# A change to a kernel

A Trainium2 kernel in raw Bass. Each change is traced through the code before it is run; then its result is given, and at the end why.

## The inputs

From the reference program:

~~~python
D_MODEL = 1024
BATCH = 1
SEQ = 512
DEPTH = 2
CHUNK = 128
RET_HEADS = 4
RET_QK_DIM = 128
RET_V_DIM = 256
RET_QK_WIDTH = RET_HEADS * RET_QK_DIM
RET_V_WIDTH = RET_HEADS * RET_V_DIM
GMLP_GROUPS = 4
GMLP_WIDTH = D_MODEL
GMLP_GROUP_DIM = GMLP_WIDTH // GMLP_GROUPS
POOL_WINDOWS = (2, 4, 8, 16)
POOL_GROUPS = 4
POOL_WIDTH = D_MODEL
POOL_GROUP_DIM = POOL_WIDTH // POOL_GROUPS
N_BRANCH = 3
BRANCH_WIDTH = D_MODEL
D_FF = 4 * D_MODEL
N_MOD = 6
ROPE_BASE = 10000.0
EPS = 1e-6
SPLITS = (RET_QK_WIDTH, RET_QK_WIDTH, RET_V_WIDTH, RET_V_WIDTH,
          GMLP_WIDTH, GMLP_WIDTH, POOL_WIDTH, N_BRANCH * D_MODEL)
D_IN = 2 * RET_QK_WIDTH + 2 * RET_V_WIDTH + 2 * GMLP_WIDTH + POOL_WIDTH + N_BRANCH * D_MODEL
N_A_LAYERS = DEPTH // 2
N_B_LAYERS = DEPTH - N_A_LAYERS
A_HEADS = 16
A_HEAD_DIM = D_MODEL // A_HEADS
A_QKV_WIDTH = 3 * A_HEADS * A_HEAD_DIM
Q_BLOCK = 128
B_GROUPS = ((128, 1), (512, 4), (2048, 16))
B_N_GROUPS = len(B_GROUPS)
B_HEADS_PER_GROUP = 8
def setup_inputs(seed=0):
    out = dict(first_inputs(seed))
    for name, value in second_inputs(seed + 1).items():
        if name != "x":
            out[name + "_2"] = value
    return out
def setup_inputs(seed=0):
    import zlib
    import numpy as np
    out = dict(_drawn_inputs(seed))
    spreads = {}
    factors = {'norm1': 4.821,
     'norm2': 3.449,
     'bs_gmlp': 2.72,
     'vnorm_gmlp': 8.0,
     'b_pool': 29.19,
     'kv_norm_g_2': 3.232,
     'ffn_conv_b_2': 2.869}
    for name, (base, spread) in spreads.items():
        noise = np.random.default_rng([zlib.crc32(name.encode()), seed]).standard_normal(out[name].shape)
        drawn = base * np.exp(spread * noise) if base else spread * noise
        out[name] = __import__('jax').numpy.asarray(drawn.astype(out[name].dtype))
    for name, factor in factors.items():
        out[name] = (out[name] * factor).astype(out[name].dtype)
    return out
~~~

## The kernel

This version passes the check below. Parts that the changes do not touch are left out, as marked.

~~~python
from contextlib import ExitStack, contextmanager
import numpy as np
import concourse.bass as bass
from concourse import mybir
F32 = mybir.dt.float32
F32R = mybir.dt.float32r
I32 = mybir.dt.int32
ACT = mybir.ActivationFunctionType
ALU = mybir.AluOpType
AX = mybir.AxisListType
P = 128
S = 512
D = 1024
KT = D // P
# ... lines 15 to 22 left out
RING = 4
# ... lines 24 to 43 left out
W_KV, W_MIX, W_FFN, W_FIN, W_FIN1, W_CW, W_CB, W_BF, W_ALL = 0, 8, 24, 40, 48, 56, 56 + 264, 56 + 352, 56 + 368
# ... lines 45 to 68 left out
def build(nc, stream, first, xT, cvec, pos, consts, decay, tables, vec1, ws, bs, vec2, wf, outT):
    with ExitStack() as ctx:
        def sb(name, shape, dt=F32):
            return ctx.enter_context(nc.sbuf_tensor(name, shape, dt))
        def sem(name):
            return ctx.enter_context(nc.semaphore(name))
# ... lines 75 to 84 left out
        with nc.sbuf_tensor("halved", [P, 3 * KT, S], F32R) as halved:
            pass
        act3 = sb("act3", [P, 3 * KT, S])
        halfB, halfA, halfM = halved[:, KT:2 * KT], halved[:, 0:KT], halved[:, 2 * KT:3 * KT]
        A, B, M = act3[:, 0:KT], act3[:, KT:2 * KT], act3[:, 2 * KT:3 * KT]
# ... lines 90 to 98 left out
        v2 = sb("v2", [P, W_ALL])
# ... lines 100 to 120 left out
        Mf = act3[:, 2 * KT:3 * KT].rearrange("p k s -> p (k s)")
# ... lines 122 to 129 left out
        sumH, sumL, root_sq = halved[:, 4], halved[:, 5], act3[:, 7]
        meanF = meanR[:].bitcast(F32)
        root_y = yF[:, 14 * S:16 * S].rearrange("p (a s) -> p a s", a=2)
# ... lines 133 to 139 left out
        out_A = lambda p: (act3[:, 17], act3[:, 16]) if p % 2 else (yF[:, S:2 * S], tab[:, 2560:3072])
# ... lines 141 to 157 left out
            at = (7 - p % 2 + KT * hp) * S
            return hF[:, at:at + S - P]
        score_bank = lambda h, j: (6, 7, 4 if h < 2 else 1, 6)[j]
        ROW_UNITS = ((0, 1), (2,), (3,))
        N_ROW_UNITS = A_HEADS // 2 * len(ROW_UNITS)
        row_cols = lambda it: slice(P, 3 * P) if it == 1 else slice(0, (it + 1) * P)
        A_BLOCKS = [(j, hp) for j in range(TT) for hp in range(2)]
        a_bank = lambda p, hp, j: 7 if p == j == 0 and hp else 3 * hp + min(j, 2)
        a_col = lambda j: 256 if j == 3 else 0
        wfraw = tab[:, 1792:1920]
        lf = tab[:, 1280:1664].rearrange("p (a b) -> p a b", a=6)
        distT, distR = dist[:, 0:S], dist[:, S:2 * S]
        def block_B(p, g, j):
            n = 12 * p + 4 * g + j
            return hF[:, n * 192:(n + 1) * 192] if n < 42 else st[:].rearrange("p a s -> p (a s)")[
                :, (n - 42) * 192:(n - 41) * 192]
        def values_into_B(first, n, g, j):
            v = block_B(first, g, j)
            return bass.AP(v.tensor, v.offset, [v.ap[0], (12 * 192, n), (128, 2), (1, 64)])
        def hi_B(n):
            return tabR[:, n] if n < 4 else scrR[:, (n - 4) * S:(n - 3) * S]
        def bias_B(hp, half):
            if hp and not half:
                return scr[:, 2 * S:2 * S + 256]
            at = 1152 + 512 * hp + 256 * (half - hp)
            return stF[:, at:at + 256]
        b_width = lambda u: S - P if u == 1 else S
        b_bank = lambda U: 2 * ((U + 1) % 2) if U else 4
        def probs_B(u, hp):
            at = (2 * u + hp) % 4 * S + (P if u == 1 else 0)
            return (tab if u >= 2 else yF)[:, at:at + b_width(u)]
        def summed_B(p, hp):
            at = (4 + 2 * (p % 2) + hp) * S
            return yF[:, at:at + S]
# ... lines 192 to 198 stand in the diff
        by_residue = lambda a: a.rearrange("p (b r) -> p r b", r=4)
        c_all = pb[:, 6:8]
        def first_at(n):
            if n < 8:
                return yF[:, n * TILE:(n + 1) * TILE]
            return act3[:, KT + 2 * (n - 8):KT + 2 * (n - 8) + 2].rearrange("p a s -> p (a s)")
        wfHL = scrR[:, 2 * S:2 * S + KT * 32].rearrange("p (k n) -> p k n", k=KT)
        midH, midL = halved[:, KT:2 * KT], halved[:, 2 * KT:3 * KT]
        gain2 = sb("gain2", [P, 8])
        stat2 = sb("stat2", [P, 16])
        r_first, r_resid = stat2[:, 0:4], stat2[:, 8:12]
        r_tok = stat[:, 8:12]
        mcol = sb("mcol", [P, 64])
        negc = sb("negc", [P, 64])
        landed = [sem(f"landed{s}") for s in range(RING)]
        first_in = [sem(f"first_in{n}") for n in range(N_FIRST)]
        shift_full = sem("shift_full")
        hi_ready = sem("hi_ready")
        lo_ready = sem("lo_ready")
        tile_done = sem("tile_done")
        half_full = sem("half_full")
        token_full = sem("token_full")
        bank_free = sem("bank_free")
        st_free = sem("st_free")
        setup_in = sem("setup_in")
        pos_in = sem("pos_in")
        vec_in = sem("vec_in")
        tab_in = sem("tab_in")
        ws_ready = sem("ws_ready")
        layer_done = sem("layer_done")
        c_act = sem("c_act")
        r_turned = sem("r_turned")
        c_in = sem("c_in")
        x_in = [sem(f"x_in{n}") for n in range(4)]
# ... lines 233 to 291 left out
        sT_summed = sem("sT_summed")
        sT_full = sem("sT_full")
        sT_exp = sem("sT_exp")
        sT_masked = sem("sT_masked")
        pv_full = sem("pv_full")
        pv_out = sem("pv_out")
        dist_in = sem("dist_in")
        b_hi = sem("b_hi")
        b_bias = sem("b_bias")
        b_row_full = sem("b_row_full")
        b_row_max = sem("b_row_max")
        b_max_full = sem("b_max_full")
        b_max = sem("b_max")
        b_max_row = sem("b_max_row")
        bT_full = sem("bT_full")
        bT_biased = sem("bT_biased")
        bT_exp = sem("bT_exp")
        b_pv_full = sem("b_pv_full")
        b_summed = sem("b_summed")
        b_total = sem("b_total")
        b_product = sem("b_product")
        b_y_hi = sem("b_y_hi")
        b_pv_out = sem("b_pv_out")
        second_mean = sem("second_mean")
        kv_rounded = sem("kv_rounded")
        r_copied = sem("r_copied")
        resid_full = sem("resid_full")
        resid_ready = sem("resid_ready")
        t_ready = sem("t_ready")
        u_ready = sem("u_ready")
        c_ready = sem("c_ready")
        product = sem("product")
        product_hi = sem("product_hi")
        conv_done = sem("conv_done")
# ... lines 326 to 331 stand in the diff
        b_row_bank = lambda c: 4 if c % 2 else 6
        B_MAX_AT = 40
        B_FIRST_AT = 46
        B_OPERANDS_AT = (0, 2, 5, 7)
        @block.sync
        def _(sp):
            freed = Count()
            def into_ring(n):
                sp.wait_ge(lo_ready, freed.next())
                sp.dma_start(raw[:, n % RING], stream[n]).then_inc(landed[n % RING], 16)
            def into_place(a, b):
                for m in range(a, b):
                    sp.dma_start(first_at(m), first[m]).then_inc(first_in[m], 16)
            sp.dma_start(cs[:, 0], cvec).then_inc(c_in, 16)
            sp.dma_start(scr[:, 0:S].bitcast(I32), pos).then_inc(pos_in, 16)
            sp.dma_start(cst[:, C_EDGE:C_ALL], consts[:, C_EDGE:C_ALL]).then_inc(freq_in, 16)
            sp.dma_start(cst[:, 0:C_FOLD], consts[:, 0:C_FOLD]).then_inc(setup_in, 16)
            for n in range(4):
                sp.dma_start(x[:, 2 * n:2 * n + 2], xT[:, 2 * n:2 * n + 2]).then_inc(x_in[n], 16)
            into_place(0, 3)
            into_ring(0)
            into_place(3, 4)
            into_ring(1)
            into_place(4, 6)
            into_ring(2)
            into_place(6, 8)
            into_ring(3)
            into_place(8, N_FIRST)
            sp.dma_start(cst[:, C_FOLD:C_EDGE], consts[:, C_FOLD:C_EDGE]).then_inc(fold_in, 16)
            early = 3 * RING
            for n in range(RING, early):
                into_ring(n)
                if n == early - 4:
                    sp.dma_start(tab[:, 0:2048], decay).then_inc(dec_in, 16)
            with repeat(sp, (TILES - early) // RING, {freed: RING}) as i:
                for s in range(RING):
                    sp.wait_ge(lo_ready, freed.next())
                    sp.dma_start(raw[:, s], stream[bass.ds(i * RING + (early + s), 1)].rearrange("a p c -> (a p) c")
# ... lines 370 to 376 stand in the diff
        def _(pool):
            pool.dma_start(v1[:], vec1).then_inc(vec1_in, 16)
            pool.dma_start(v2[:], vec2).then_inc(vec_in, 16)
            banks, layers, vecs, sq, osq, osr, lr = Count(4), Count(), Count(), Count(), Count(), Count(), Count()
            def sum_squares():
                pool.wait_ge(squared, sq.next())
                for k in range(1, KT - 2):
                    pool.wait_ge(squared, sq.next())
                    pool.tensor_tensor(A[:, 0], A[:, 0], A[:, k], ALU.add)
                    pool.drain()
                for k, c, full in ((KT - 2, HALF[0], 1), (KT - 2, HALF[1], 0), (KT - 1, HALF[1], 1)):
                    pool.wait_ge(squared, sq.next(2 if k == KT - 2 and not full else 1))
                    pool.tensor_tensor(A[:, 0, c], A[:, 0, c], A[:, k, c], ALU.add)
                    ins = pool.drain()
                    if full:
                        ins.then_inc(sq_sum, 1)
            def sum_last():
                pool.wait_ge(squared, sq.next())
                for k in range(1, KT - 3):
                    pool.wait_ge(squared, sq.next())
                    pool.tensor_tensor(A[:, 0], A[:, 0], A[:, k], ALU.add)
                    pool.drain()
                for half, c in enumerate(HALF):
                    for k in (KT - 3,) if half else (KT - 3, KT - 2):
                        pool.wait_ge(squared, sq.next(2 if half else 1))
                        pool.tensor_tensor(A[:, 0, c], A[:, 0, c], A[:, k, c], ALU.add)
                        ins = pool.drain()
                    ins.then_inc(sq_sum, 1)
            def sum_all(double=False, split=False):
                for k in range(KT):
                    pool.wait_ge(squared, sq.next(2 if double else 1))
                    if k:
                        pool.tensor_tensor(A[:, 0], A[:, 0], A[:, k], ALU.add)
                        if double:
                            pool.tensor_tensor(B[:, 0], B[:, 0], B[:, k], ALU.add)
                        pool.drain()
                if split:
                    pool.sem_inc(late_added, 1)
# ... lines 415 to 417 left out
                pool.sem_inc(sq_sum, 1)
# ... lines 419 to 427 left out
            for l in range(LAYERS):
# ... lines 429 to 432 left out
                pool.sem_inc(ws_seen, 1)
# ... lines 434 to 476 left out
            pool.wait_ge(bank_free, banks.next(12))
            for p in range(B_PAIRS):
                if p:
                    pool.wait_ge(b_row_max, 4 * p)
                for hp in range(2):
                    for g, (half, at) in enumerate(((0, 0), (1, 0), (1, P))):
                        w = 256 if g == 0 else P
                        h = C_SLOPE + 8 * g + 2 * p + hp
                        pool.tensor_scalar(bias_B(hp, half)[:, at:at + w],
                                           distR[:, half * 256 + at:half * 256 + at + w],
                                           cst[:, h:h + 1], None, ALU.mult)
                pool.drain().then_inc(b_bias, 1)
            pool.wait_ge(bT_exp, 1)
            pool.memset(yF[:, 2 * S:4 * S].rearrange("p (h s) -> p h s", h=2)[:, :, 0:P], 0.0)
            pool.drain()
            for p in range(B_PAIRS):
                if p >= 2:
                    pool.wait_ge(b_total, p - 1)
                for u in (1, 2):
                    for hp in range(2):
                        pool.wait_ge(bT_exp, 2 * (4 * p + u) + hp + 1)
                        total = summed_B(p, hp)
                        if u == 1:
                            first, second = (yF[:, (2 * n + hp) * S:(2 * n + hp + 1) * S] for n in range(2))
                            pool.tensor_tensor(total, first, second, ALU.add)
                        else:
                            natural = total.rearrange("p (b r) -> p b r", r=4)
                            part = probs_B(u, hp).rearrange("p (r b) -> p b r", r=4)
                            pool.tensor_tensor(natural, natural, part, ALU.add)
                        pool.drain().then_inc(b_summed, 1)
                if p >= 2:
                    pool.wait_ge(b_y_hi, p - 1)
                    pool.tensor_tensor(yBL[:, p - 2], out_B(p - 2)[1], yBH[:, p - 2].bitcast(F32), ALU.subtract)
                    pool.drain().then_inc(y_ready, 1)
# ... lines 511 to 516 stand in the diff
            h_k, y_k, half_k = Count(), Count(), Count()
            sq, rope, sc, vn, mix = (Count() for _ in range(5))
            qs = Count()
            on, ss, rs, squares, rounded = Count(1), Count(), Count(), Count(), Count()
            pe.sem_inc(tile_done, 4)
            pe.sem_inc(o_full, 1)
            def three(out, whi, wlo, ahi, alo, first, last):
                pe.matmul(out, whi, ahi, start=first, stop=False)
                pe.matmul(out, whi, alo, start=False, stop=False)
                return pe.matmul(out, wlo, ahi, start=False, stop=last)
            def tile_T(s, aH, aL, ks=KT, ready=None, ada=False, between={}):
                pe.wait_ge(lo_ready, tiles.next(5 if ada and s == 3 else 1))
                pe.wait_ge(bank_free, banks.next())
                for k in range(ks):
                    if k in between:
                        between[k]()
                    if ready is not None:
                        pe.wait_ge(ready[0], ready[1] + k + 1)
                    w = slice(k * P, (k + 1) * P)
                    ins = three(pb[:, s], hi[:, s, w], lo[:, s, w], aH[:, k], aL[:, k], k == 0, k == ks - 1)
                ins.then_inc(tile_done, 1)
            def first_T(aH, aL, ready, ks=KT, between={}):
                for k in range(ks):
                    if k in between:
                        between[k]()
                    w = slice(k * P, (k + 1) * P)
                    if ready[0] is h_ready:
                        pe.wait_ge(h_rounded, rounded.next())
                    else:
                        pe.wait_ge(ready[0], ready[1] + k + 1)
                    for s in range(3):
                        if k == 0:
                            pe.wait_ge(lo_ready, tiles.next())
                            pe.wait_ge(bank_free, banks.next())
                        pe.matmul(pb[:, s], hi[:, s, w], aH[:, k], start=k == 0, stop=False)
# ... lines 552 to 749 left out
            def last_tiles_halved(aH, aL):
                for s in (2, 3):
                    pe.wait_ge(lo_ready, tiles.next())
                    pe.wait_ge(bank_free, banks.next())
                    half_tile(s, s, aH, aL, HALF[0]).then_inc(half_full, 1)
                half_tile(2, 6, aH, aL, HALF[1], {3: lambda: half_sums(0)}).then_inc(tile_done, 1)
                half_spread(0)
                half_tile(3, 7, aH, aL, HALF[1]).then_inc(tile_done, 1)
            def final_mean(half):
                pe.wait_ge(sq_sum, ss.next())
                for k in (0, KT - 2, KT - 1) if half else (0, KT - 1):
                    if k:
                        pe.wait_ge(squared, squares.next((2 if k == KT - 2 else 1) if half else KT))
                    ins = pe.matmul(pb[:, 4 + half, HALF[0]], meanF.to_broadcast([P, P]), A[:, k, HALF[half]],
                                    start=k == 0, stop=k == KT - 1)
                ins.then_inc(summed, 1)
            def final_tiles(aH, aL, ks):
                for s in (1, 2, 3):
                    pe.wait_ge(lo_ready, tiles.next())
                    pe.wait_ge(bank_free, banks.next())
                    half_tile(s, s, aH, aL, HALF[0], ks=ks).then_inc(half_full, 1)
                pe.wait_ge(bank_free, banks.value(-1))
                half_tile(1, 0, aH, aL, HALF[1], {3: lambda: final_mean(0)}, ks).then_inc(tile_done, 1)
                half_tile(2, 6, aH, aL, HALF[1], ks=ks).then_inc(tile_done, 1)
                half_tile(3, 7, aH, aL, HALF[1], ks=ks).then_inc(tile_done, 1)
            def first_tiles_halved(h0):
                for half, c in enumerate(HALF):
# ... lines 777 to 833 left out
            for l in range(LAYERS):
# ... lines 835 to 843 left out
                v_tok = act3[:, KT:2 * KT].rearrange("p (j a) s -> p j (a s)", j=TT)
# ... lines 845 to 1015 left out
            for g in range(2):
                for s in range(RING):
                    pe.wait_ge(lo_ready, tiles.next())
                    for t in range(TT):
# ... lines 1020 to 1029 left out
                        elif s == RING - 1:
# ... lines 1031 to 1037 left out
                        if t % 2:
# ... lines 1039 to 1044 left out
                            elif u == N_ROW_UNITS + 2:
                                row_maxima()
            def scores_A(p):
# ... lines 1048 to 1061 left out
                for j in range(TT):
# ... lines 1063 to 1066 left out
                    elif j < 2:
# ... lines 1068 to 1073 left out
            def values_A(p):
# ... lines 1075 to 1077 left out
                elif p:
# ... lines 1079 to 1143 left out
            def scores_B(U):
                p, u = U // 4, U % 4
                g, w, at = max(0, u - 1), b_width(u), b_bank(U)
                q, k = act3[:, 4 * g + p], act3[:, 12 + 4 * g + p]
                if U in (1, 2):
                    pe.wait_ge(bank_free, banks.value(-2 * U))
                elif U:
# ... lines 1151 to 1185 left out
            for g in range(3):
                for s in range(RING):
                    pe.wait_ge(lo_ready, tiles.next())
                    for t in range(TT):
# ... lines 1190 to 1199 left out
                        elif s == RING - 1:
# ... lines 1201 to 1244 left out
        def _(act):
# ... lines 1246 to 1249 left out
            act.sem_inc(bank_free, 4)
            def tick(s, static=None, ada=False):
# ... lines 1252 to 1259 left out
                act.activation(hi[:, s], raw[:, s], ACT.Copy).then_inc(hi_ready, 1)
# ... lines 1261 to 1267 left out
            def to_st(s, scale=1.0, bias=0.0, func=ACT.Identity, bank=None):
                act.wait_ge(st_free, stf.next())
                b = s if bank is None else bank
                act.activation(st[:, s:s + 1], pb[:, b:b + 1], func, bias=bias, scale=scale).then_inc(bank_free, 1)
            def tiles_T(n, drain, uses_st=True, last=False, peel=False, ada=False, x_steps={}):
                def body(i, first=False):
                    for s in range(RING):
# ... lines 1275 to 1278 left out
                        elif s or not first:
# ... lines 1280 to 1303 left out
            def square(k):
                act.activation(act3[:, at(k)], x[:, at(k)], ACT.Square).then_inc(squared, 1)
            def root(a=0, b=4):
                act.wait_ge(summed, sums.next())
                act.activation(stat[:, 8 + a:8 + b], pb[:, 4, a:b], ACT.Sqrt, bias=epsc, scale=1.0 / D).then_inc(rooted, 1)
            xa, hs = Count(), Count()
            def to_x_halved(shift, peel=False):
# ... lines 1311 to 1313 left out
                def rounded(half, k):
                    c = HALF[half]
# ... lines 1316 to 1323 left out
                square_of(KT - 2, HALF[0])
                square_of(KT - 1, HALF[0])
                root(0, 2)
                tick(3)
                square_of(KT - 2, HALF[1])
                for k in range(4):
                    rounded(0, k)
                square_of(KT - 1, HALF[1])
# ... lines 1332 to 1341 left out
            def to_late(dst, gain, double=False, second=None):
                def work(k):
                    act.wait_ge(x_added, xa.next())
                    act.activation(dst[:, k], x[:, k], ACT.Identity, bias=0.0, scale=gain[:, k:k + 1]).then_inc(h_rounded, 1)
                    square(k)
                    if double:
                        act.activation(B[:, k], x[:, k], ACT.Square, scale=v2[:, W_FIN1 + k:W_FIN1 + k + 1]).then_inc(squared, 1)
                    if second is not None:
                        act.activation(yH[:, k], x[:, k], ACT.Identity, bias=0.0, scale=second[:, k:k + 1]
# ... lines 1351 to 1353 left out
            def wide_rows():
                tick(0)
                act.wait_ge(late_added, la.next())
                act.activation(sumH, A[:, 0], ACT.Copy).then_inc(late_rounded, 1)
                act.wait_ge(summed, sums.next())
                act.activation(rows, pb[:, 5], ACT.Abs_reciprocal_sqrt, bias=epsc, scale=-2.0)
# ... lines 1360 to 1370 left out
            def late_rows(double=False):
# ... lines 1372 to 1377 left out
                act.activation(rows, pb[:, 5], ACT.Copy).then_inc(r_copied, 1)
            def round_h(shift=None, tick_at=None):
                for k in range(KT):
                    if k == tick_at:
                        tick(0)
                    act.wait_ge(h_scaled, hs.next())
                    act.activation(hH[:, k], st[:, k % 4], ACT.Identity, bias=0.0 if shift is None else shift[:, k:k + 1]
                                   ).then_inc(h_rounded, 1)
            act.wait_ge(c_in, 16)
            act.activation(cs[:, 1], cs[:, 0], ACT.Silu).then_inc(c_act, 1)
            for k in range(KT):
                if k % 2 == 0:
                    act.wait_ge(x_in[k // 2], 16)
                square(k)
            act.wait_ge(freq_in, 16)
            act.activation(cs[:, 2, 0:1], epsc, ACT.Sqrt)
            act.wait_ge(trig_arg, 1)
            act.activation(cosT, sinT, ACT.Abs)
            root()
            def first_hi(s):
                split.next()
                act.wait_ge(landed[s], land[s].next(16))
                act.activation(hi[:, s], raw[:, s], ACT.Copy).then_inc(hi_ready, 1)
            first_hi(0)
            for k in range(KT):
                act.wait_ge(xr_ready, k + 1)
                act.wait_ge(mod_ready, k + 1)
                scale, shift = geff[:, k:k + 1], mod[:, k:k + 1]
                act.activation(hH[:, k], A[:, k], ACT.Identity, bias=shift, scale=scale).then_inc(h_rounded, 1)
                if k == KT - 1:
                    continue
                if k >= 4:
                    act.wait_ge(h_pool, k - 3)
                act.activation(st[:, k % 4], A[:, k], ACT.Identity, bias=shift, scale=scale)
                act.drain().then_inc(h_full, 1)
                if k < RING - 1:
# ... lines 1414 to 1419 stand in the diff
                def drain(i, s):
                    to_st(s, func=ACT.Identity if s % 2 else ACT.Sigmoid)
                tiles_T(16, drain, ada=ada)
            of, means, oa = Count(1), Count(), Count()
            for l in range(LAYERS):
                def drain_to(first, func):
                    def drain(i, s):
                        act.activation(act3[:, at(i * RING + s + first), :], pb[:, s:s + 1], func
                                       ).then_inc(bank_free, 1)
                    return drain
                def drain_tok(first, func):
                    def drain(i, t):
                        act.activation(act3[:, bass.ds(i + first + 2 * t, 1), :], pb[:, t:t + 1], func
                                       ).then_inc(bank_free, 1)
                    return drain
                tiles_T(8, lambda i, s: None, uses_st=False, peel=True)
                tiles_N(2, drain_tok(8, ACT.Copy))
                def head_out(h):
                    for e in range(2):
                        o = pb[:, 2 + 2 * (h % 2) + e]
                        act.wait_ge(o_full, of.next())
                        act.activation(A[:, h + 4 * e], o, ACT.Copy)
                        act.activation(Osq[h % 2][:, e * S:(e + 1) * S], o, ACT.Square, scale=R_V ** -0.5
                                       ).then_inc(osq_ready, 1)
                def root_of(h):
                    act.wait_ge(summed, sums.next())
                    if h >= 2:
                        act.wait_ge(o_normed, 1 + 8 * l + 2 * (h - 1))
                    act.activation(r_head(h), pb[:, mean_bank(h)], ACT.Abs_reciprocal_sqrt, bias=epsc)
                    act.drain()
                    act.activation(rr_head(h), r_head(h), ACT.Square).then_inc(rooted, 1)
                def rounded_sum(h):
                    act.wait_ge(osq_added, oa.next())
                    act.activation(sqH(h), Osq[h % 2][:, 0:S], ACT.Copy).then_inc(osq_rounded, 1)
# ... lines 1454 to 1472 left out
                for n in range(KT):
# ... lines 1474 to 1477 left out
                    act.activation(A[:, n], pb[:, s], ACT.Copy).then_inc(bank_free, 1)
                pairs()
                for g in range(4):
                    tick(g)
                    act.wait_ge(tile_done, done.next())
                    for e in range(2):
                        n = 2 * g + e
                        to_st(n % 4, scale=v1[:, span(l * V_ALL + (V_PS + n), 1)], bias=bpps[:, n:n + 1])
# ... lines 1486 to 1498 left out
            def conv_ffn(layer):
                wide_rows()
                first = 0
                for j, n in enumerate(SLABS):
# ... lines 1503 to 1508 left out
                    for i in range(2 * n):
# ... lines 1510 to 1516 left out
                        w, b = (v2[:, a + layer * k * UP + ch:a + layer * k * UP + ch + 1] for a, k in (
                            (W_CW + 2 * UP, 3), (W_CB, 1)))
                        act.wait_ge(u_ready, us.next())
                        act.activation(A[:, s], st[:, s], ACT.Identity, scale=w, bias=b).then_inc(c_ready, 1)
                        if i % 2 == 0 and m:
                            act.wait_ge(product, pr.next())
                            act.activation(midH[:, m - 1], A[:, 2 * (m - 1) % RING], ACT.Copy).then_inc(product_hi, 1)
# ... lines 1524 to 1529 left out
            def split_hi(first):
                for n in range(8):
# ... lines 1532 to 1536 left out
                    act.activation(halved[:, first + n], st[:, s], ACT.Copy).then_inc(qk_hi, 1)
            split_hi(0)
            act.wait_ge(f_full, 1)
            act.activation(zT[0:32], pb[0:32, 4], ACT.Copy).then_inc(zT_ready, 1)
# ... lines 1541 to 1543 left out
            act.activation(lf[:, 2], lf[:, 1], ACT.Exp, scale=-1.0)
# ... lines 1545 to 1548 left out
            for g in range(2):
                for s in range(RING):
                    tick(s)
                if g:
                    act.wait_ge(max_full, 1)
                    for a in (0, 64):
                        act.activation(mRow[a:a + 16], pb[0:16, 7], ACT.Copy, scale=-1.0).then_inc(max_row, 1)
                    done.next(RING)
                for t in range(2 if g else TT):
# ... lines 1558 to 1562 left out
                    act.activation(values_into(4 * g, 4, t), src, ACT.Identity, bias=0.0, scale=r_tok[:, t:t + 1])
# ... lines 1564 to 1572 left out
            def values_out_A(p):
# ... lines 1574 to 1577 left out
                act.activation(o, pb[:, pv_bank(p, 0)], ACT.Copy).then_inc(pv_out, 1)
                act.wait_ge(pv_full, 2 * p + 2)
                act.activation(l, pb[:, pv_bank(p, 1)], ACT.Copy).then_inc(pv_out, 1)
# ... lines 1581 to 1586 left out
            late_tiles(to_late(yH, v2[:, W_FFN:W_FFN + 8]), ACT.Abs_reciprocal_sqrt)
            conv_ffn(0)
            late_tiles(to_late(hH, v2[:, W_MIX + 8:W_MIX + 16], second=v2[:, W_KV:W_KV + 8]))
            late_rows()
            act.activation(scr[:, S:2 * S].rearrange("p (r b) -> p r b", r=4), by_residue(pb[:, 5]), ACT.Copy
                           ).then_inc(r_turned, 1)
            tiles_T(24, lambda i, s: None, uses_st=False, peel=True)
            def max_rows():
                act.wait_ge(b_max, 1)
                for a in (0, 64):
                    act.activation(cRow[a:a + 8], pb[0:8, 6], ACT.Copy, scale=-1.0).then_inc(b_max_row, 1)
                    act.activation(mRow[a:a + 8].rearrange("p (r b) -> p r b", r=4), by_residue(pb[0:8, 6]), ACT.Copy,
                                   scale=-1.0).then_inc(b_max_row, 1)
            def operands(p):
# ... lines 1601 to 1605 left out
                for n in range(6):
                    act.activation(hi_B(n), act3[:, 12 * (n // 3) + 4 * (n % 3) + p], ACT.Copy)
                act.drain().then_inc(b_hi, 1)
            for g in range(3):
# ... lines 1610 to 1616 left out
                for t in range(TT):
# ... lines 1618 to 1620 left out
                    act.activation(values_into_B(0, 3, g, t), src[:, 0:3], ACT.Identity, bias=0.0, scale=r)
                    act.activation(values_into_B(3, 1, g, t), src[:, 3:4], ACT.Identity, bias=0.0, scale=r)
# ... lines 1623 to 1634 left out
            def values_out_B(p):
# ... lines 1636 to 1638 left out
                act.activation(out_B(p)[0], pb[:, 4 + 2 * (p % 2)], ACT.Copy).then_inc(b_pv_out, 2)
            def total_out_B(p):
                act.wait_ge(b_total, p + 1)
                act.activation(out_B(p)[1], pb[:, 5 + 2 * (p % 2)], ACT.Copy).then_inc(b_pv_out, 2)
            def rounded_B(p):
                act.wait_ge(b_product, p + 1)
                act.activation(yBH[:, p], out_B(p)[1], ACT.Copy).then_inc(b_y_hi, 1)
            for U in range(B_UNITS):
                exps_B(U)
                if U >= 5 and U % 4 == 1:
                    values_out_B(U // 4 - 1)
                    total_out_B(U // 4 - 1)
                    if U >= 9:
                        rounded_B(U // 4 - 2)
            values_out_B(B_PAIRS - 1)
            total_out_B(B_PAIRS - 1)
            act.activation(cs[:, 2, 0:1], epsc, ACT.Abs_reciprocal_sqrt)
            work = to_late(yH, v2[:, W_FFN + 8:W_FFN + 16])
            tick(0)
            for s in range(RING):
                done.next()
                if s + 1 < RING:
                    tick(s + 1)
                for n in (2 * s, 2 * s + 1):
                    work(n)
            conv_ffn(1)
            def final_square(k, c):
                act.wait_ge(x_added, xa.next())
                act.activation(A[:, k, c], x[:, k, c], ACT.Square).then_inc(squared, 1)
            def final_root(half):
                c = HALF[half]
                act.wait_ge(summed, sums.next())
                act.activation(root_y[:, 0, c], pb[:, 4 + half, HALF[0]], ACT.Abs_reciprocal_sqrt, bias=epsc, scale=-2.0)
                act.drain()
                act.activation(root_y[:, 1, c], root_y[:, 0, c], ACT.Square).then_inc(rooted, 1)
            act.activation(cs[:, 2, 0:1], epsc, ACT.Abs_reciprocal_sqrt)
            for n in range(KT - 3):
                tick(n % RING, TILES - KT + n)
                if n:
                    final_square(n - 1, slice(0, S))
            final_square(KT - 4, slice(0, S))
            for half, c in enumerate(HALF):
# ... lines 1681 to 1686 stand in the diff
            land = [Count() for _ in range(RING)]
            lands = lambda n: {c: 16 * n for c in land}
            done = Count(4)
            ring = {split: RING, drained: RING, done: RING, **lands(1)}
            dve.sem_inc(lo_ready, 4)
            dve.sem_inc(st_free, 4)
            dve.sem_inc(o_normed, 1)
            def ada_sum(s, m):
                w = raw[:, s].rearrange("p (a e) -> p a e", a=2)
                dve.tensor_tensor_reduce(w, w, c_all, 1.0, 0.0, ALU.mult, ALU.add, m).then_inc(lo_ready, 1)
            four = stat[:, 0:4]
            def take(i, m):
                dve.drain()
                dve.tensor_copy(mod[:, bass.ds(i * RING + m, RING)], four)
                dve.drain()
            def tick(s, static=None, ada=None, width=TILE):
                s = (s + AHEAD) % RING
                if static is not None and static + AHEAD >= TILES:
                    return
                at_land = land[s].next(16)
                if ada is not None:
                    dve.wait_ge(landed[s], at_land)
                    ada_sum(s, ada)
                    return
                dve.wait_ge(hi_ready, split.next())
                dve.tensor_tensor(lo[:, s, 0:width], raw[:, s, 0:width], hi[:, s, 0:width].bitcast(F32), ALU.subtract
                                  ).then_inc(lo_ready, 1)
            rf = Count()
            def bodies(n, body, last=False, steps=None):
                if last:
                    for i in range(n):
                        body(i)
                else:
                    with repeat(dve, n, steps or ring) as i:
# ... lines 1721 to 1724 left out
            def tiles_T(n, work, last=False, peel=False, ada=None, from_bank=False):
                def body(i, first=False):
                    for s in range(RING):
# ... lines 1728 to 1734 left out
                        elif s or not first:
# ... lines 1736 to 1739 left out
                        elif from_bank:
# ... lines 1741 to 1766 left out
            def newton(bank, y, v, t, scale):
                dve.wait_ge(rooted, roots.next())
                if scale is None:
                    v = bank
                else:
                    dve.tensor_scalar(v, bank, scale, EPS, ALU.mult, ALU.add)
# ... lines 1773 to 1804 left out
            def kv_rest(k):
                g = W_KV + k
                dve.wait_ge(kv_rounded, kvs.next())
                dve.scalar_tensor_tensor(yL[:, k], x[:, k], v2[:, g:g + 1], yH[:, k].bitcast(F32), ALU.mult,
# ... lines 1809 to 1825 left out
            def rstd():
                newton(pb[:, 4, 0:4], stat[:, 8:12], stat[:, 12:16], stat[:, 4:8], 1.0 / D)
                dve.sem_inc(rs_ready, 1)
            def add_halved(gate, gain, shift, peel=False):
# ... lines 1830 to 1832 left out
                def rstd_of(half):
                    a, b = 2 * half, 2 * half + 2
                    newton(pb[:, 4, a:b], stat[:, 8 + a:8 + b], stat[:, 12 + a:12 + b], stat[:, 4 + a:4 + b], 1.0 / D)
                    dve.sem_inc(rs_ready, 1)
                def scaled(half, k):
                    c = HALF[half]
                    dve.scalar_tensor_tensor(st[:, k % 4, c], x[:, k, c], gain[:, k:k + 1], pb[:, 5 + half, HALF[0]],
                                             ALU.mult, ALU.mult).then_inc(h_scaled, 1)
                def rest(half, k):
                    c = HALF[half]
# ... lines 1843 to 1852 left out
                for n in (KT - 2, KT - 1):
                    dve.wait_ge(half_full, halves_in.next())
                    add(n, n % RING, HALF[0]).then_inc(bank_free, 1)
# ... lines 1856 to 1858 left out
                add(KT - 2, 6, HALF[1])
# ... lines 1860 to 1864 left out
                for k in range(KT):
                    if k == 2:
                        dve.wait_ge(tile_done, done.next())
                        add(KT - 1, 7, HALF[1])
# ... lines 1869 to 1896 left out
            dve.sem_inc(mix_free, 2)
# ... lines 1898 to 1917 left out
            dve.sem_inc(layer_done, 1)
# ... lines 1919 to 1925 left out
            dve.sem_inc(half_squares, 1)
# ... lines 1927 to 1929 left out
            dve.sem_inc(half_squares, 1)
# ... lines 1931 to 1991 left out
            def merge(i, s, first):
# ... lines 1993 to 1996 left out
                if first:
                    dve.tensor_tensor(act3[:, n], g, b, ALU.mult)
                else:
                    dve.tensor_tensor(b, g, b, ALU.mult)
                    dve.drain()
                    dve.tensor_tensor(act3[:, n], act3[:, n], b, ALU.add)
# ... lines 2003 to 2019 left out
            for l in range(LAYERS):
# ... lines 2021 to 2031 left out
                for n in range(2 * R_HEADS):
                    if l and n:
                        tick(n % RING)
                    elif l == 0 and n + 1 < 2 * R_HEADS:
# ... lines 2036 to 2069 left out
                def y_ret(i, s):
                    o = act3[:, bass.ds(i * 2 + 4 * (s % 2) + s // 2, 1), :]
# ... lines 2072 to 2075 left out
                    dve.sem_inc(st_free, 1)
                tiles_T(8, y_ret)
                dve.wait_ge(c_spread, l + 2)
                dve.sem_inc(c_seen, 1)
# ... lines 2080 to 2083 left out
                for t in range(TT):
                    vt = act3[:, 8 + 2 * t:10 + 2 * t].rearrange("p a s -> p (a s)")
# ... lines 2086 to 2100 left out
                for t in range(TT):
                    vt = act3[:, 8 + 2 * t:10 + 2 * t].rearrange("p a s -> p (a s)")
# ... lines 2103 to 2145 left out
                for g in range(4):
                    tick(g, width=TILE if g else S)
                    done.next()
                    for e in range(2):
# ... lines 2150 to 2152 left out
                        dve.sem_inc(st_free, 1)
                def last_branch(i, s):
                    if s % 2:
# ... lines 2156 to 2158 left out
                        dve.tensor_tensor(b, M[:, n], b, ALU.add)
# ... lines 2160 to 2164 left out
                        dve.sem_inc(st_free, 2)
# ... lines 2166 to 2169 left out
                def hidden(i, s):
# ... lines 2171 to 2175 left out
                        dve.sem_inc(st_free, 1)
# ... lines 2177 to 2180 left out
                if l < LAYERS - 1:
                    first_vectors(l + 1)
                    add_halved(40, geff, mod[:, 0:8])
                    dve.sem_inc(layer_done, 1)
                else:
                    dve.tensor_tensor(gain2[:], v2[:, W_FIN1:W_FIN1 + 8], v2[:, W_MIX:W_MIX + 8], ALU.mult)
                    dve.drain().then_inc(gain_ready, 1)
                    late_tiles(lambda k: late_rest(k, hH, hL, gain2), gate=40)
                    dve.sem_inc(layer_done, 1)
            gt, cr, ph = Count(), Count(), Count()
            def conv_ffn(layer):
# ... lines 2192 to 2197 left out
                for j, n in enumerate(SLABS):
# ... lines 2199 to 2204 left out
                    for i in range(2 * n):
# ... lines 2206 to 2221 left out
                        w = [v2[:, a:a + 1] for a in (W_CW + (layer * 3 + k) * UP + ch for k in range(2))]
# ... lines 2223 to 2257 left out
            def tiles_split(scale, hi_at, dst):
# ... lines 2259 to 2261 left out
                for n in range(8):
# ... lines 2263 to 2267 left out
                    dve.scalar_tensor_tensor(st[:, s], pb[:, s], scale, rows, ALU.mult, ALU.mult).then_inc(bank_free, 1)
# ... lines 2269 to 2271 left out
                    if hi_at == 0:
                        dve.scalar_tensor_tensor(x[:, n], x[:, n], v2[:, W_FIN1 + n:W_FIN1 + n + 1], pb[:, 6], ALU.mult,
# ... lines 2274 to 2278 left out
            for t in range(TT):
                dve.scalar_tensor_tensor(lf[:, 0, t * 16:(t + 1) * 16], pb[:, 7, t * 16:(t + 1) * 16], r_tok[:, t:t + 1],
                                         v2[:, W_BF:W_BF + 16], ALU.mult, ALU.add)
# ... lines 2282 to 2328 left out
            dve.sem_inc(bank_free, 2)
# ... lines 2330 to 2337 left out
            late_tiles(lambda k: late_rest(k, yH, yL, v2[:, W_FFN:W_FFN + 8]))
            conv_ffn(0)
            late_tiles(lambda k: late_rest(k, hH, hL, v2[:, W_MIX + 8:W_MIX + 16]))
# ... lines 2341 to 2343 left out
            for n in range(24):
                s, scale = n % RING, 0.125 if n < 12 else 1.0
# ... lines 2346 to 2349 left out
                if n % 12 < 4:
                    dve.scalar_tensor_tensor(act3[:, n], pb[:, s], scale, rows, ALU.mult, ALU.mult).then_inc(bank_free, 1)
                else:
                    dve.scalar_tensor_tensor(act3[:, n].rearrange("p (r b) -> p r b", r=4), by_residue(pb[:, s]), scale,
# ... lines 2354 to 2425 left out
            for s in range(RING):
# ... lines 2427 to 2429 left out
                    dve.tensor_tensor(x[:, n], pb[:, n], x[:, n], ALU.add).then_inc(bank_free, 1)
                    dve.drain().then_inc(x_added, 1)
                if s + 1 < RING:
                    tick(s + 1)
                for n in ((), (0, 1), (), range(2, KT))[s]:
                    late_rest(n, yH, yL, v2[:, W_FFN + 8:W_FFN + 16])
            tick(0)
            conv_ffn(1)
            def last_add(n, bank, c):
                ins = dve.tensor_tensor(x[:, n, c], pb[:, bank, c], x[:, n, c], ALU.add)
                dve.drain().then_inc(x_added, 1)
                return ins
            def final_rstd(half):
                r, rr = root_y[:, 0, HALF[half]], root_y[:, 1, HALF[half]]
                dve.wait_ge(rooted, roots.next())
                dve.scalar_tensor_tensor(rr, pb[:, 4 + half, HALF[0]], -0.5 * EPS, rr, ALU.add, ALU.mult)
                dve.drain()
                dve.scalar_tensor_tensor(rr, rr, 1.5, r, ALU.add, ALU.mult)
                dve.drain()
            def scaled_out(half, a, b):
                c = HALF[half]
                for k in range(a, b):
                    dve.scalar_tensor_tensor(act3[:, k, c], x[:, k, c], v2[:, W_FIN + k:W_FIN + k + 1], root_y[:, 1, c],
                                             ALU.mult, ALU.mult).then_inc(out_ready, 1)
            for n in range(KT - 3):
                tick(n % RING, TILES - KT + n)
                dve.wait_ge(tile_done, done.next())
                last_add(n, n % RING, slice(0, S)).then_inc(bank_free, 1)
            for n in (KT - 3, KT - 2, KT - 1):
                dve.wait_ge(half_full, halves_in.next())
                last_add(n, n % RING, HALF[0])
            final_rstd(0)
            for n, bank, a, b in ((KT - 3, 0, 0, 3), (KT - 2, 6, 3, 5), (KT - 1, 7, 5, KT)):
                dve.wait_ge(tile_done, done.next())
# ... lines 2464 to 2470 stand in the diff
    i, j = np.arange(P)[:, None], np.arange(P)[None]
    c[:, C_ID:C_ID + P] = i == j
    c[:, C_FOLD:C_FOLD + 16] = i % 16 == np.arange(16)[None]
    c[:, C_ONES:C_ONES + P] = 1
    c[:, C_CAUSAL:C_CAUSAL + P] = np.where(j > i, f(NEG), f(0))
    for g in range(4):
        w = 2 ** (g + 1)
        c[:, C_EDGE + 16 * g:C_EDGE + 16 * g + 16] = w / np.minimum(np.arange(1, 17), w)
    half = P // 2
    freq = f(10000.0) ** (-np.arange(half, dtype=f) / f(half))
    c[:, C_FREQ] = np.concatenate([freq, freq])
    c[:, C_SIGN] = np.where(np.arange(P) < half, 1, -1)
    c[:, C_EPS] = EPS
    c[:, C_HALFPI] = np.pi / 2
    c[:, C_SLOPE:C_SLOPE + 24] = np.exp2(-8.0 * np.arange(1, 25) / 24)
    log_gamma = np.log1p(-np.power(2.0, -5.0 - np.arange(R_HEADS)))
    rel = np.arange(S)[None] - i
    decay = np.stack([np.where(rel >= 0, np.exp(lg * np.maximum(rel, 0)), 0) for lg in log_gamma], 1).astype(f)
    t = np.zeros((P, 3 * S), f)
    q, b = np.arange(P)[None] - i, np.arange(256)[None] - P
    t[:, 0:P] = np.where(q >= 0, -q, NEG)
    t[:, P:2 * P] = np.where(q <= 0, -q - P, NEG)
    t[:, 2 * P:3 * P] = np.where(q >= 0, -4 * q, NEG)
    t[:, 3 * P:4 * P] = np.where((q >= 0) & (q % 4 == 0), -4 * q, NEG)
    t[:, S:S + 256] = np.where((i >= b) & (i - b <= P), b - i, NEG)
    t[:, S + 256:S + 384] = np.where(q <= 0, 4 * q, NEG)
    t[:, S + 384:S + 512] = np.where((q <= 0) & (q % 4 == 0), 4 * q, NEG)
    t[:, 2 * S:3 * S] = np.arange(S)[None] >= i
    return c, decay.reshape(P, 2048), t
def tiles_t(w):
    k, c = w.shape
    t = w.reshape(k // P, P, c // P, P).transpose(2, 1, 0, 3).reshape(c // P, P, k)
    return np.pad(t, ((0, 0), (0, 0), (0, TILE - k))) if k < TILE else t
def tiles_n(w):
# ... lines 2505 to 2572 left out
~~~

## The check

Each version is built for the chip and then run in the instruction-level simulator with its race detector on. The run must end, and the outputs must be finite and agree with the reference within bounds. A version can fail by a data race, a semaphore race, a deadlock, NaN or inf, wrong values, a read of memory that it has not written, or a refusal by the build. The simulator fills memory that was never written with NaN and refuses most reads of bytes that still belong to an earlier tile.

## Change 1, to the kernel above

~~~diff
--- before.py
+++ after.py
@@ -192,7 +192,8 @@
         def out_B(p):
             at = 8 + 2 * (p % 2)
             return yF[:, at * S:(at + 1) * S], yF[:, (at + 1) * S:(at + 2) * S]
-        OUTS = [(0, n, 2) for n in range(0, KT, 2)] + [(1, n, 2) for n in range(0, KT - 2, 2)] + [(1, KT - 2, 1), (1, KT - 1, 1)]
+        POOL_OUTS = 2
+        OUTS = [(0, n, 2) for n in range(0, KT, 2)] + [(1, n, 2) for n in (2, 0, 4)] + [(1, KT - 2, 1), (1, KT - 1, 1)]
         HALF = (slice(0, S // 2), slice(S // 2, S))
         B_PAIRS, B_UNITS = 4, 16
         yBH, yBL = halved[:, 12:16], halved[:, 16:20]
@@ -326,6 +327,9 @@
         gated = sem("gated")
         gain_ready = sem("gain_ready")
         out_ready = sem("out_ready")
+        out_gained = sem("out_gained")
+        out_rstd = sem("out_rstd")
+        out_pool = sem("out_pool")
         out_done = sem("out_done")
         block = ctx.enter_context(nc.Block())
         B_ITEMS_AT = {4 + 10 * p + c: (p, c) for p in range(B_PAIRS) for c in (0, 2)}
@@ -370,7 +374,10 @@
                                  ).then_inc(landed[s], 16)
             for half, n, size in OUTS:
                 c = HALF[half]
-                sp.wait_ge(out_ready, KT * half + n + size)
+                if half and n < POOL_OUTS:
+                    sp.wait_ge(out_pool, POOL_OUTS)
+                else:
+                    sp.wait_ge(out_ready, KT * half + n + size - POOL_OUTS * half)
                 sp.dma_start(outT[:, n:n + size, c], act3[:, n:n + size, c]).then_inc(out_done, 16)
             sp.wait_ge(out_done, 16 * len(OUTS))
         @block.gpsimd
@@ -511,6 +518,11 @@
             banks.next(12)
             sum_all(split=True)
             sum_last()
+            c = HALF[1]
+            pool.wait_ge(out_gained, POOL_OUTS)
+            pool.wait_ge(out_rstd, 1)
+            for k in range(POOL_OUTS):
+                pool.tensor_tensor(act3[:, k, c], M[:, k, c], root_y[:, 1, c], ALU.mult).then_inc(out_pool, 1)
         @block.tensor
         def _(pe):
             tiles, banks = Count(4), Count()
@@ -1414,6 +1426,7 @@
                     first_hi(k + 1)
                 elif k == RING - 1:
                     act.activation(sinT, sinT, ACT.Sin).then_inc(trig, 1)
+                elif k == RING:
                     act.activation(cosT, cosT, ACT.Sin, scale=-1.0, bias=cst[:, C_HALFPI:C_HALFPI + 1]
                                    ).then_inc(trig, 1)
             def pairs(ada=False):
@@ -1681,6 +1694,10 @@
                 for k in (KT - 3, KT - 2, KT - 1):
                     final_square(k, c)
                 final_root(half)
+                if half == 0:
+                    for k in range(POOL_OUTS):
+                        act.activation(M[:, k, HALF[1]], x[:, k, HALF[1]], ACT.Copy, scale=v2[:, W_FIN + k:W_FIN + k + 1]
+                                       ).then_inc(out_gained, 1)
         @block.vector
         def _(dve):
             split, drained = Count(), Count(4)
@@ -2464,7 +2481,8 @@
                 last_add(n, bank, HALF[1])
                 scaled_out(0, a, b)
             final_rstd(1)
-            scaled_out(1, 0, KT)
+            dve.sem_inc(out_rstd, 1)
+            scaled_out(1, POOL_OUTS, KT)
 def constants():
     f = np.float32
     c = np.zeros((P, C_ALL), f)
~~~

### Trace

1. Hunks in diff order.
   - `OUTS`: the second-half stores become n = 2, 0, 4, then 6 and 7 singly. `POOL_OUTS = 2` is new.
   - Three semaphores are new: `out_gained`, `out_rstd`, `out_pool`.
   - The SP store loop: stores with half 1 and n < 2 wait on `out_pool`; the other half-1 counts on `out_ready` drop by 2.
   - The Pool tail: two `tensor_tensor` products read `M[:, k, c]` and `root_y[:, 1, c]` and write `act3[:, k, c]`, for k = 0, 1 and c = `HALF[1]`.
   - The ACT first pass: the cosine `Sin` moves from k = 3 to k = 4.
   - The ACT tail: after `final_root(0)`, two `Copy` activations scale `x[:, k, HALF[1]]` into `M[:, k, HALF[1]]`.
   - The DVE tail: `out_rstd` is incremented and `scaled_out(1, 2, KT)` replaces `scaled_out(1, 0, KT)`.

2. Store counts. Do the thresholds match the increments? The half-0 `scaled_out` calls cover 0..3, 3..5 and 5..8, giving `out_ready` = 8. Half 1 then adds k = 2..7, reaching 14. Thresholds for half 1: n = 2 gives 8+2+2-2 = 10, after k = 2, 3. n = 4 gives 12, n = 6 gives 13, n = 7 gives 14. For n = 0 SP waits for `out_pool` 2, which the two Pool products supply. `OUTS` has 4+3+2 = 9 entries, the old 4+3+2 as well, so the final `16 * len(OUTS)` is met. The counts agree.

3. Does Pool read `root_y[:, 1, HALF[1]]` too early? `final_rstd(1)` ends in `dve.drain()`, and `dve.sem_inc(out_rstd, 1)` follows that drain. Pool waits for 1. The old square value that ACT wrote there is overwritten by DVE before the increment. Closed by the drain.

4. Does Pool overwrite `act3[:, 0:2, HALF[1]]`, which is `A[:, 0:2]`, while squares are still needed? PE reads `A[:, 0, HALF[1]]` in `final_mean(1)`; its last matmul increments `summed`; ACT's `final_root(1)` waits for that and increments `rooted`; DVE waits for `rooted` before `out_rstd`. Pool's own reads in `sum_last` are followed by `pool.drain()`. That chain orders the write after all those readers. DVE now leaves k = 0, 1 of half 1 alone, so no second writer exists. All operands of the product are SBUF, as GpSimd requires.

5. Are ACT's reads of `x[:, 0:2, HALF[1]]` final? For n < KT-3 = 5, `last_add(n, n % RING, slice(0, S))` adds the whole row and increments `x_added` on the drain. ACT runs `final_square(0)` through `final_square(4)`, each after `x_added`, before the new loop. Later `last_add` calls touch rows 5..7 only. `v2[:, W_FIN + k]` was loaded through `vec_in` at the start and `v2` columns are used long before by ACT. The reads are sound.

6. The cosine move. Sine still runs at k = 3 and cosine at k = 4, on one in-order queue, so `trig` counts 1 then 2 in the same meaning. Iteration 4 does not `continue` (only k = 7 does). Could the extra wait `h_pool` ≥ 1 in front of the cosine form a cycle? The consumers of `trig` stand in left-out lines; nothing printed makes `h_pool`, `xr_ready` or `mod_ready` depend on the second `trig`. No fault is shown.

7. Who else owns the bytes of `M[:, 0:2]`? The allocation reads `with nc.sbuf_tensor("halved", [P, 3 * KT, S], F32R) as halved: pass`, which releases the space at once, and the next line is `act3 = sb("act3", [P, 3 * KT, S])`. Both are [128, 24, 512] of 4-byte elements, so `halved` and `act3` lie on the same bytes. `M = act3[:, 16:24]`, and `midH, midL = halved[:, KT:2 * KT], halved[:, 2 * KT:3 * KT]`, so `midL = halved[:, 16:24]`. Hence `M[:, 0]` is `midL[:, 0]` and `M[:, 1]` is `midL[:, 1]`, byte for byte: slots 16 and 17, 2 KiB each per partition.

8. Is `midL` dead when ACT writes? It is the low half of the FFN hidden activations: ACT writes `midH[:, m - 1]` under `product_hi`, and `midL` is its companion. PE's `final_tiles(aH, aL, ks)` multiplies the last weight tiles by such a pair; the call itself is left out, but the pair named for the FFN is `midH, midL`, and `three` reads the low operand through `pe.matmul(out, whi, alo, ...)`. For any `ks` of at least 2, chunks k = 0 and 1 are read, columns `HALF[1]`, in each second-half tile.

9. Where do the writes fall against these reads? The PE order is: half-0 tiles s = 1, 2, 3; then `half_tile(1, 0, aH, aL, HALF[1], {3: lambda: final_mean(0)}, ks)`; then `half_tile(2, 6, aH, aL, HALF[1], ks=ks)`; then `half_tile(3, 7, aH, aL, HALF[1], ks=ks)`. The mean of half 0 is issued inside the first of the three, as the entry keyed 3. Its last matmul increments `summed`. ACT's `final_root(0)` waits for exactly this, issues two activations, and then runs the new copies into `M[:, 0, HALF[1]]` and `M[:, 1, HALF[1]]`.

10. Does anything hold ACT back until tiles 2 and 3 are done? Between `final_root(0)` and the new activations there is no wait at all. The `x_added` waits for half 1, which do follow `tile_done`, come in the next iteration's `final_square` calls, after the copies. The other semaphores seen by ACT here (`squared`, `rooted`, `out_gained`) are increments. PE in turn waits in tiles 2 and 3 on nothing that ACT's copies raise: `out_gained` is awaited by Pool only. So the writes to slots 16 and 17, columns 256..511, and the PE reads of the same bytes for chunks 0 and 1 of tiles 2 and 3 have no edge in either direction.

11. How wide is the overlap? After `summed`, PE still has the rest of tile 1 plus two whole half tiles, each with three matmuls per chunk of 256 columns, while ACT needs two activations before the first copy. The Trainium skill's overview says that engines run in parallel and synchronize only through semaphores, and calls unsynchronized access to the same memory a real hazard. A low operand replaced by scaled `x` values would also spoil output rows 6 and 7, yet the missing order is there on every schedule.

12. Remaining place: ACT `Copy` with a per-partition `scale`. The activation-table page of the Trainium skill allows scale as a per-partition pointer for any function, with Copy getting its own operand handling by the back end; an illegality is not shown.

13. Weighing. Store counts, the Pool product, the reciprocal root and `x` are ordered. The scratch choice `M` is not: it aliases `midL`, whose second-half columns PE still reads after it signals `summed`. The left-out call of `final_tiles` is the one residual doubt. The forecast is a data race between ACT's write of `M[:, 0:2, HALF[1]]` and PE's matmul reads of `midL`, reported ahead of any wrong values.

Verdict before the run: it fails with a data race (chance of passing: 12 in 100).

### Result

The version failed with a data race.

~~~text
RaceCondition: Single-core race (core 0)
WRITE(act3) without proper synchronization with prior op READ(halved) which is PE instruction #14700, but this WRITE is only synchronized with PE instructions through #14689.
Prior Instruction I-11797 :  PE Matmult out=[dt.float32@pb_set+3328:[[4096, 128], [1, 256]]] in=[dt.float32r@halved_set+8448:[[12288, 128], [1, 256]], dt.float32r@hi_set+2048:[[4096, 128], [1, 128]]] start_tensor_calc=False stop_tensor_calc=False tile_size=(128, 128) tile_position=(0, 0) 
Current Instruction I-15495 : ACT Activation out=[dt.float32@act3_set+8448:[[12288, 128], [1, 256]]] in=[dt.float32@x_set+256:[[4096, 128], [1, 256]], 0, dt.float32@v2_set+40:[[424, 128], [1, 1]], 0] func=ActivationFunctionType.Copy  update:S[out_gained]++1
~~~

## Trying a fix

Steps 7 to 10 found it: offset 8448 is slot 16, column 256, in `halved` and `act3`; PE #14700 reads it, ACT is ordered only through #14689. The copies need an edge from tile 7; the second `final_root` has one, and `M` stays usable without guessing at other scratch.

~~~diff
--- before.py
+++ after.py
@@ -1695,5 +1695,5 @@
                     final_square(k, c)
                 final_root(half)
-                if half == 0:
+                if half == 1:
                     for k in range(POOL_OUTS):
                         act.activation(M[:, k, HALF[1]], x[:, k, HALF[1]], ACT.Copy, scale=v2[:, W_FIN + k:W_FIN + k + 1]
~~~

In the second round `final_square(KT - 1, c)` waits for an `x_added` that DVE raises only after the last `tile_done`, so every read of `midL` precedes the copies. No count changes, and neither `final_root(1)` nor `out_rstd` depends on `out_gained`, so no cycle arises. The remaining risk is a second fault at Pool's products, which the first run never reached; their printed orderings look complete. Chance of passing: 90 in 100.

The patched version passed the check.

The run confirms that the copies may stand after the second `final_root`; the patched version was not run on a chip. The patch cures the fault and keeps Pool's two products. It gives up the overlap of the copies with the second-half tiles. That each `tile_done` follows all reads of its half tile rests on the left-out body of `half_tile`; the pass in the simulator agrees with it. A variant could leave the copies early: they would go to `act3[:, 2:4, HALF[1]]`, whose squares Pool has read before the first `sq_sum` of `sum_last`, and Pool would take rows 2 and 3.

## Why change 1 failed

The deciding rule, from the Trainium skill's overview, is that engines run in parallel and synchronize only through semaphores: bytes that another engine still reads need a semaphore before the overwrite. `summed` covers only the matmuls up to the mean.

Before the change ACT's last loop, over the two halves, put no scratch in `M`; it wrote to `A` and `root_y`. In the failing version a chip could feed scaled `x` into the matmul (not run).

The trace in hindsight. The trace's forecast was right, by the right cause; steps 7, 9 and 10 decided it and hold. Step 8 inferred from left-out lines that `final_tiles` takes `midH, midL`; steps 9 to 11 inferred the body of `half_tile`. The message confirms an unordered read of slot 16 in the bank 6 tile; it does not name the reads of slot 17 or of the bank 7 tile. The doubt in step 6 about the cosine move is settled for the simulator: the patched version keeps that move and passes.

To carry over. When a change uses a spare slice as scratch, work out every other tensor on the same bytes and check that the write is ordered after the earlier reads and writes under each name, here after all matmuls on `midL` and not after the mean issued among them.
